# Two adaptively modulated transformer blocks with convolution, attention and feed-forward layers

A Trainium2 kernel in Tile, and a series of changes to it. Each change is traced through the code, then its result is given.

A Python list `items` fixes the order of weight tiles, raw rows, calls and phases, and `run_items` emits instructions from it. Weights are loaded by DMA into raw SBUF slots, split into a high and a low `F32R` half, and multiplied on TensorE into the two-slot `pmain` tiles of PSUM. Each finished unit runs a `done` callback, mostly ScalarE and VectorE work, which may append closures to the queue `bg`; each weight half then pops up to `pops` closures, and `flush` empties the queue. Tags with few slots (`k4` has two, `acc4` and each tag of `big` have one) are reused from stage to stage. Tile derives the semaphores and slot waits from the accesses, so correctness rests on the order in which the closures are emitted.

## The inputs

The reference program's inputs, by name, type and shape:

~~~text
x: float32 [1, 256, 2048]
c: float32 [1, 2048]
ada_w: float32 [1, 2048, 12288]
ada_b: float32 [1, 12288]
mix_pre_g: float32 [1, 2048]
mix_post_g: float32 [1, 2048]
w_in: float32 [1, 2048, 5120]
conv_w: float32 [1, 31, 1024]
conv_b: float32 [1, 1024]
conv_ln_g: float32 [1, 1024]
conv_ln_b: float32 [1, 1024]
w_out: float32 [1, 2048, 2048]
ffn_pre_g: float32 [1, 2048]
ffn_post_g: float32 [1, 2048]
w_gate: float32 [1, 2048, 5632]
w_up: float32 [1, 2048, 5632]
w_down: float32 [1, 5632, 2048]
c_2: float32 [1, 2048]
ctx_2: float32 [1, 256, 2048]
c_ctx_2: float32 [2048]
norm_mix_g_2: float32 [1, 2048]
norm_ffn_g_2: float32 [1, 2048]
w_ada_2: float32 [1, 2048, 12288]
b_ada_2: float32 [1, 12288]
na_w_qkv_2: float32 [1, 2048, 6144]
na_q_g_2: float32 [1, 128]
na_k_g_2: float32 [1, 128]
na_rpb_2: float32 [1, 16, 15, 31]
na_w_o_2: float32 [1, 2048, 2048]
gm_w_in_2: float32 [0, 2048, 8192]
gm_v_g_2: float32 [0, 4096]
gm_w_s_2: float32 [0, 16, 128, 128]
gm_b_s_2: float32 [0, 16, 128]
gm_w_out_2: float32 [0, 4096, 2048]
sc_w_in_2: float32 [0, 2048, 6144]
sc_conv_w_2: float32 [0, 3, 2048]
sc_w_out_2: float32 [0, 2048, 2048]
ffn_w_up_2: float32 [1, 2048, 11008]
ffn_conv_w_2: float32 [1, 3, 11008]
ffn_conv_b_2: float32 [1, 11008]
ffn_w_down_2: float32 [1, 5504, 2048]
~~~

## The kernel

This version passes the check below. Parts that the changes do not touch are left out, as marked.

~~~python
from collections import deque
from contextlib import ExitStack
import concourse.bass as bass
import concourse.tile as tile
from concourse import mybir
from concourse.masks import make_identity
from concourse._compat import with_exitstack
F32 = mybir.dt.float32
F32R = mybir.dt.float32r
AF = mybir.ActivationFunctionType
ALU = mybir.AluOpType
AX = mybir.AxisListType
PSUM = bass.MemoryType.PSUM
P = 128
D = 2048
KD = D // P
T = 256
SCALE = 128 ** -0.5
NEG = -1e30
RAW_BUFS = 4
HALF_BUFS = 4
class WTile:
    def __init__(self, src, nk, ncols, mm):
        self.src, self.nk, self.ncols, self.mm, self.pops = src, nk, ncols, mm, 1
        first = (nk + 1) // 2
        self.halves = [(0, first), (first, nk)] if nk > 1 else [(0, 1)]
class Raw:
    def __init__(self, src, fn, ncols=2048):
        self.src, self.fn, self.nk, self.ncols = src, fn, 2048 // ncols, ncols
        self.early = False
class Call:
    def __init__(self, fn):
        self.fn = fn
class Phase(Call):
    def __init__(self, name, fn):
        self.name, self.fn = name, fn
@with_exitstack
def blocks_kernel(ctx: ExitStack, tc: tile.TileContext, A, out):
    nc = tc.nc
    cpool = ctx.enter_context(tc.tile_pool(name="cpool", bufs=1))
    big = ctx.enter_context(tc.tile_pool(name="big", bufs=1))
    wpool = ctx.enter_context(tc.tile_pool(name="wpool", bufs=1))
    sp = ctx.enter_context(tc.tile_pool(name="sp", bufs=1))
    pmain = ctx.enter_context(tc.tile_pool(name="pmain", bufs=2, space=PSUM))
    paux = ctx.enter_context(tc.tile_pool(name="paux", bufs=1, space=PSUM))
    ctx.enter_context(tc.manual_schedule())
    uid = [0]
    def nm(s):
        uid[0] += 1
        return f"{s}_{uid[0]}"
    def bigt(tag, dt=F32, shape=(P, KD, T)):
        return big.tile(list(shape), dt, tag=tag, name=nm(tag))
    def st(tag, shape, bufs=1, dt=F32):
        return sp.tile(list(shape), dt, tag=tag, name=nm(tag), bufs=bufs)
    def aux():
        return paux.tile([P, 512], F32, tag="a", name=nm("a"), bufs=3)
    table = [None]
    def log_exp_table():
        if table[0] != AF.Exp:
            nc.scalar.preload_act_table_set("natural_log_exp_and_others")
            table[0] = AF.Exp
    def act(o, i, f=AF.Copy, scale=1.0, bias=None, **kw):
        if f in (AF.Ln, AF.Exp):
            log_exp_table()
        elif f in (AF.Silu, AF.Sigmoid):
            table[0] = f
        if bias is None:
            nc.scalar.activation(o, i, f, scale=scale, **kw)
        else:
            nc.scalar.activation(o, i, f, bias=bias, scale=scale, **kw)
    tt = nc.vector.tensor_tensor
    ts = nc.vector.tensor_scalar
    stt = nc.vector.scalar_tensor_tensor
    def split(hi, lo, src):
        act(hi, src)
        tt(lo, src, hi.bitcast(F32), ALU.subtract)
    ident = cpool.tile([P, P], F32, tag="ident", name="ident")
    make_identity(nc, ident)
    ones = cpool.tile([P, P], F32, tag="ones", name="ones")
    nc.vector.memset(ones, 1.0)
    eps6 = cpool.tile([P, 1], F32, tag="eps6", name="eps6")
    nc.vector.memset(eps6, 1e-6)
    eps5 = cpool.tile([P, 1], F32, tag="eps5", name="eps5")
    nc.vector.memset(eps5, 1e-5)
    cmask = cpool.tile([P, 3, P], F32, tag="cmask", name="cmask")
# ... lines 86 to 90 left out
    wmask = cpool.tile([P, 64], F32, tag="wmask", name="wmask")
# ... lines 92 to 100 left out
    def rev(ap):
        return bass.AP(ap.tensor, ap.offset + 63, [ap.ap[0], [64, ap.shape[1] // 64], [-1, 64]])
    def grid(ap):
        return ap.rearrange("p (g c) -> p g c", c=64)
    def rows(ap):
        return ap.rearrange("(n p) -> n p", p=P)
# ... lines 107 to 129 left out
    def load_cols(gi):
# ... lines 131 to 133 left out
        col = cpool.tile([P, n], F32, tag=f"vcol{gi}", name=f"vcol{gi}")
# ... lines 135 to 140 left out
    cact = cpool.tile([P, 3, KD], F32, tag="cact", name="cact")
    act(cact[:, 0, :], vec["c"], AF.Silu)
    qkv = sp.tile([P, 10, T], F32, tag="qkv", name="qkv")
# ... lines 144 to 147 left out
    conv_rate = [0]
    def wsrc(ap, k0, nk, c0, ncols):
        return ap[k0 * P:(k0 + nk) * P, c0:c0 + ncols].rearrange("(k p) c -> p k c", p=P)
    raw_slots = [(wpool.tile([P, 2048], F32, tag=f"raw{i}", name=f"raw{i}"), None) for i in range(RAW_BUFS)]
    def release(it):
        raw_slots.append(it.slot)
    def more_slots(tag):
        t = bigt(tag, shape=(P, 2, 2048))
        return [t[:, 0, :], t[:, 1, :]]
    def run_items():
# ... lines 158 to 176 left out
        def pump():
            while raws:
                it = raws[0]
                usable = [x for x in raw_slots if x[1] in (None, it.phase)]
                if not usable:
                    return
                raws.popleft()
                it.slot = usable[0]
                raw_slots.remove(it.slot)
                it.raw = it.slot[0][:, :it.nk * it.ncols]
                if it.nk > 1:
                    it.raw = it.raw.rearrange("p (k c) -> p k c", c=it.ncols)
                nc.sync.dma_start(out=it.raw, in_=it.src)
        def splits(upto):
            while state["split"] < upto and seq:
# ... lines 192 to 205 left out
                hi = wpool.tile([P, 1024], F32R, tag="hi", name=nm("hi"), bufs=HALF_BUFS)
                lo = wpool.tile([P, 1024], F32R, tag="lo", name=nm("lo"), bufs=HALF_BUFS)
                w = (b - a) * it.ncols
                hv = hi[:, :w].rearrange("p (k c) -> p k c", c=it.ncols)
                lv = lo[:, :w].rearrange("p (k c) -> p k c", c=it.ncols)
                split(hv, lv, it.raw[:, a:b, :] if it.nk > 1 else it.raw.unsqueeze(1))
                it.parts[h] = (hv, lv)
                if h == len(it.halves) - 1:
                    release(it)
                state["split"] += 1
            pump()
        for it in items:
            pump()
            if isinstance(it, Phase):
                raw_slots[:] = [x for x in raw_slots if x[1] is None] + [(t, it.name) for t in it.fn()]
            elif isinstance(it, Call):
                it.fn()
            elif isinstance(it, Raw) and it.early:
                if seq and seq[0][0] is it:
                    seq.popleft()
                    if not it.fn(it.raw):
                        release(it)
                    pump()
            elif isinstance(it, Raw):
                assert it.raw is not None
                if not it.fn(it.raw):
                    release(it)
                pump()
            else:
                for h in range(len(it.halves)):
                    n = it.h0 + h
                    splits(n + HALF_BUFS)
                    done = it.mm(it, h)
                    for j in ([n] if done is None else done):
                        free[j] = True
                    for _ in range(it.pops):
                        if bg:
                            bg.popleft()()
                    budget = conv_rate[0]
                    while conv_q and budget > 0:
                        cost, f = conv_q.popleft()
                        budget -= cost
                        f()
    class Unit:
        def __init__(self, done):
            self.ps, self.done, self.banks = None, done, set()
            self.left = 0
        def tile(self):
            if self.ps is None:
                self.ps = pmain.tile([P, 1024], F32, tag="m", name=nm("m"))
            return self.ps
        def mm(self, c0, w, lhsT, rhs, last):
            ps = self.tile()
            b = c0 // 512
            nc.tensor.matmul(ps[:, c0:c0 + w], lhsT, rhs, start=b not in self.banks,
                             stop=last, skip_group_check=True)
            self.banks.add(b)
        def finish(self):
            self.left -= 1
            if self.left == 0:
                self.done(self.ps)
    def feat_mms(u, hv, lv, ncols, klist, ktot, xs, cbase, part=None):
        nm_ = ncols // P
        steps = [(m, x) for x in klist for m in range(nm_)]
        if part:
            steps = [(m, x) for m in range(nm_) for x in klist]
        for n, (m, (a, kx, pos)) in enumerate(steps):
# ... lines 273 to 279 left out
            if part and last and m % 2 == 1:
                part(u.ps, m // 2)
    def feat_unit(groups, korder, xs, done, part=None):
        u = Unit(done)
        ktot = len(korder)
        tiles = []
        nk = min(2048 // groups[0][2], ktot)
        for kb in range(0, ktot, nk):
            ks = korder[kb:kb + nk]
            for ap, c0, ncols, cbase in groups:
                def mm(it, h, ks=ks, kb=kb, ncols=ncols, cbase=cbase):
                    a, b = it.halves[h]
                    hv, lv = it.parts[h]
                    feat_mms(u, hv, lv, ncols,
                             [(i - a, ks[i][1], kb + i) for i in range(a, b)],
                             ktot, xs(), cbase,
                             part if b + kb == ktot else None)
                    if h == len(it.halves) - 1:
                        u.finish()
                r = ks[0][0]
                assert [k[0] for k in ks] == list(range(r, r + len(ks)))
                tiles.append(WTile(wsrc(ap, r, len(ks), c0, ncols), len(ks), ncols, mm))
        u.left = len(tiles)
        return tiles
    def tok_unit(ap, c0, ncols, xs, done):
        u = Unit(done)
        nk = 2048 // ncols
        tiles = []
        for kb in range(0, KD, nk):
            def mm(it, h, kb=kb):
                a, b = it.halves[h]
                hv, lv = it.parts[h]
                for i in range(a, b):
                    k = kb + i
                    for xh, xl, t, col in xs():
                        tk = slice(t * P, (t + 1) * P)
                        u.mm(col, ncols, xh[:, k, tk], hv[:, i - a, :], False)
                        u.mm(col, ncols, xh[:, k, tk], lv[:, i - a, :], False)
                        u.mm(col, ncols, xl[:, k, tk], hv[:, i - a, :], k == KD - 1)
                if h == len(it.halves) - 1:
                    u.finish()
            tiles.append(WTile(wsrc(ap, kb, nk, c0, ncols), nk, ncols, mm))
        u.left = len(tiles)
        return tiles
    full = [(k, k) for k in range(KD)]
    def rsqrt(ps, scale, eps, shape, tag):
        n = shape[1]
        s = st(tag + "s", [P, 512])[:, :n]
        r = st(tag + "r", [P, 512])[:, :n]
        act(s, ps, AF.Ln, scale=scale, bias=eps[:, 0:1])
        act(r, s, AF.Exp, scale=-0.5)
        ts(ps, ps, scale, eps[:, 0:1], ALU.mult, ALU.add)
        tt(s, r, r, ALU.mult)
        stt(s, s, -0.5, ps, ALU.mult, ALU.mult)
        stt(r, s, 1.5, r, ALU.add, ALU.mult)
        return r
    mod1 = cpool.tile([P, 6, KD], F32, tag="mod1", name="mod1")
    mod2 = cpool.tile([P, 6, KD], F32, tag="mod2", name="mod2")
    modc = cpool.tile([P, 2, KD], F32, tag="modc", name="modc")
    def ada_tail(ps, dests):
        sb = st("adasb", [P, 512])
        act(sb, ps)
        def tail():
            pt = aux()
            for b in range(4):
                nc.tensor.transpose(pt[:, b * P:(b + 1) * P], sb[:, b * P:(b + 1) * P], ident)
            v = pt.rearrange("p (b j r) -> p j b r", b=4, j=4)
            for n, dst, bias in dests():
# ... lines 348 to 350 left out
    def ada_mms(ps, c, raw, start, stop):
        for j in range(4):
            nc.tensor.matmul(ps[32 * j:32 * j + 32, :], c, raw[:, 512 * j:512 * j + 512],
                             start=start, stop=stop)
# ... lines 355 to 362 left out
    def ada_vec(ap, chunk, col, dests):
        box = {}
        def step(it, raw, k):
            c = col(k)[:, 0:1]
            if k == 0:
                box["it"], box["acc"] = it, raw
                ts(raw, raw, c, None, ALU.mult)
                return True
            acc = box["acc"]
            for h in range(2):
                hs = slice(1024 * h, 1024 * h + 1024)
                stt(acc[:, hs], raw[:, hs], c, acc[:, hs], ALU.mult, ALU.add)
            if k == KD - 1:
                def total():
                    ps = paux.tile([P, 512], F32, tag="ada", name=nm("ada"), bufs=1)
                    ada_mms(ps, ones[:, 0:32], acc, True, True)
                    ada_tail(ps, dests)
                    release(box["it"])
                bg.append(total)
        return ada_items(ap, chunk, step)
    def ada_job(ap, chunk, cols, dests):
        box = {}
        def step(it, raw, k):
            if k == 0:
                box["ps"] = paux.tile([P, 512], F32, tag="ada", name=nm("ada"), bufs=1)
            ada_mms(box["ps"], cols(k), raw, k == 0, k == KD - 1)
            if k == KD - 1:
                ada_tail(box["ps"], dests)
        return ada_items(ap, chunk, step)
    def flush():
        while bg:
            bg.popleft()()
    def slot(*fns):
        def f():
            for g in fns:
                g()
        return f
    def col1(k):
        return cact[:, 0, k:k + 1].to_broadcast([P, 32])
    def col2(k):
        return cact[:, 1, k:k + 1].to_broadcast([P, 32])
    def col2c(k):
        return cpair[:, k].rearrange("p a b -> p (a b)")
    def b1(i):
        return vec["ada_b"][:, i * KD:(i + 1) * KD]
    def b2(i):
        return vec["b_ada_2"][:, i * KD:(i + 1) * KD]
    def scale_col(name, g, sc):
        t = cpool.tile([P, KD], F32, tag=name, name=name)
        stt(t, sc, 1.0, g, ALU.add, ALU.mult)
        return t
    def prod_col(name, a, b):
        t = cpool.tile([P, KD], F32, tag=name, name=name)
        tt(t, a, b, ALU.mult)
        return t
    cols = {}
    ada1 = A["ada_w"][0]
    xT = bigt("x")
    xs_tok = bigt("y", shape=(P, 2, D))
    xsT = bigt("mlo")
    box = {}
    def load_x(raw, i):
        sc = pmain.tile([P, 1024], F32, tag="m", name=nm("m"))
        ss = st("ss", [P, 2], bufs=2)
        for j in range(2):
            act(sc, raw[:, 1024 * j:1024 * j + 1024], AF.Square, accum_out=ss[:, j:j + 1])
        s1 = st("ss1", [P, 1], bufs=2)
        tt(s1, ss[:, 0:1], ss[:, 1:2], ALU.add)
        r = rsqrt(s1, 1.0 / D, eps6, [P, 1], "h")
        ts(xs_tok[:, i, :], raw, r, None, ALU.mult)
        tk = slice(i * P, (i + 1) * P)
        for src, dst in ((raw, xT), (xs_tok[:, i, :], xsT)):
            for q in range(2):
                ps = pmain.tile([P, 8, P], F32, tag="m", name=nm("m"))
                for j in range(8):
                    c = q * 8 + j
                    nc.tensor.transpose(ps[:, j, :], src[:, c * P:(c + 1) * P], ident)
                act(dst[:, q * 8:q * 8 + 8, tk], ps)
    for i in range(2):
        items.append(Raw(A["x"][0, i * P:(i + 1) * P, :], lambda raw, i=i: load_x(raw, i)))
    gq = cpool.tile([P, 1], F32, tag="gq", name="gq")
# ... lines 444 to 451 left out
    items.append(Call(other_cols))
    def modulated(src, hh, hl, a, b, k0, n):
        tmp = st("k4", [P, 1024], bufs=2)[:, :n * T].rearrange("p (a t) -> p a t", a=n)
        for i in range(n):
            k = k0 + i
            act(hh[:, k, :], src[:, i, :], AF.Identity, scale=a[:, k:k + 1], bias=b[:, k:k + 1])
            ts(tmp[:, i, :], src[:, i, :], a[:, k:k + 1], b[:, k:k + 1], ALU.mult, ALU.add)
        tt(hl[:, k0:k0 + n, :], tmp, hh[:, k0:k0 + n, :].bitcast(F32), ALU.subtract)
    def hx():
        return [(box["hh"], box["hl"], 0)]
    w_in = A["w_in"][0]
    NA = 6
    def start_entry():
        box["hh"], box["hl"] = bigt("hhi", F32R), bigt("hlo", F32R)
        box["a1"] = cpool.tile([P, KD], F32, tag="a1", name="a1")
        pm = [pmain.tile([P, 1024], F32, tag="m", name=nm("m")) for _ in range(2)]
        box["ag"] = [pm[i // 2][:, 512 * (i % 2):512 * (i % 2) + 512] for i in range(4)] + [aux(), aux()]
        box["tr"] = aux()
        box["ada"] = paux.tile([P, 512], F32, tag="ada", name=nm("ada"), bufs=1)
# ... lines 471 to 506 left out
    def entry_w(k):
        src = w_in[k * P:(k + 1) * P, 3072:5120].rearrange("p (x c) -> p x c", x=2)[:, :, 0:NA * P]
        return WTile(src, 2, NA * P, lambda it, h: entry_mm(it, h, k))
# ... lines 510 to 520 left out
    def cw(tap, n):
        t, o = ("conv_w0", tap) if tap < 16 else ("conv_w1", tap - 16)
        return vec[t][:, o * 8 + n:o * 8 + n + 1]
# ... lines 524 to 532 left out
        def total(i):
            ps = aux()
            for n in range(8):
                nc.tensor.matmul(ps[:, :T], ones, cv[:, i, n, :], start=n == 0, stop=n == 7)
            return ps[:, :T]
        def mean():
            b["mu"] = st("mu", [P, T])
            act(b["mu"], total(0), scale=1.0 / 1024)
        def center(q):
            n = slice(4 * q, 4 * q + 4)
            tt(cv[:, 0, n, :], cv[:, 0, n, :], wide(b["mu"]), ALU.subtract)
            act(cv[:, 1, n, :], cv[:, 0, n, :], AF.Square)
        def var():
            r = rsqrt(total(1), 1.0 / 1024, eps5, [P, T], "h")
            b["r"] = st("mu", [P, T])
            nc.vector.tensor_copy(b["r"], r)
# ... lines 549 to 556 left out
    def glu(n, ps):
        sg = st("k4", [P, 1024], bufs=2)[:, :T]
        act(sg, ps[:, T:2 * T], AF.Sigmoid)
        tt(box["cv"][:, 1, n, :], ps[:, :T], sg, ALU.mult)
    def conv(chunks):
        for tap in [30] + list(range(30)):
            for n in chunks:
                conv_q.append((1, lambda n=n, tap=tap: conv_tap(n, tap)))
    def ag_done(ps):
        for i in range(2):
            glu(NA + i, ps[:, 512 * i:512 * i + 512])
        conv(range(NA, 8))
        conv_q.extend((4, f) for f in ln_stages())
    def attn1_stages(hp):
        q, k, v = box["q1"], box["k1"], box["v1"]
        mh, ml = box["mh"], box["ml"]
# ... lines 573 to 611 left out
        return [s0, slot(e0, s1), slot(n0, e1), slot(t0, n1), slot(o0, t1), o1]
    def v1_done(hp):
        def f(ps):
            box["v1"] = qkv[:, 4:6, :]
            act(box["v1"], ps[:, :512].rearrange("p (a t) -> p a t", a=2))
            bg.extend(attn1_stages(hp))
        return f
    def qk1_done(ps):
        flush()
        box["q1"], box["k1"] = qkv[:, 0:2, :], qkv[:, 2:4, :]
        act(box["q1"], ps[:, :512].rearrange("p (a t) -> p a t", a=2), scale=SCALE)
        act(box["k1"], ps[:, 512:].rearrange("p (a t) -> p a t", a=2))
    def spread(work, extra, first=0):
        res, n = list(work[:first]), 0
        rest = work[first:]
        for i, w in enumerate(rest):
            res.append(w)
            while n < len(extra) * (i + 1) // len(rest):
                res.append(extra[n])
                n += 1
        return res
    def ssq(j, src):
        if j == 0:
            box["acc"] = st("acc4", [P, 1024])
            act(box["acc"], src, AF.Square)
            return
        sq = st("k4", [P, 1024], bufs=2)
        act(sq, src, AF.Square)
        acc = box["acc"]
        def add():
            tt(acc, acc, sq, ALU.add)
        bg.append(add)
        if j == 2:
            def fold():
                tt(acc[:, :512], acc[:, :512], acc[:, 512:], ALU.add)
                tt(acc[:, :T], acc[:, :T], acc[:, T:512], ALU.add)
            bg.append(fold)
    def ssq_part(b, src):
        if b == 0:
            flush()
            log_exp_table()
            box["tot"] = aux()
        tot = box["tot"][:, :T]
        sq = st("k4", [P, 1024], bufs=2)[:, :512]
        act(sq, src, AF.Square)
        if b == 0:
            nc.tensor.matmul(tot, ones, box["acc"][:, :T], start=True, stop=False)
        for i in range(2):
            nc.tensor.matmul(tot, ones, sq[:, i * T:(i + 1) * T], start=False, stop=b == 1 and i == 1)
    def inv_rms(ps):
        return rsqrt(ps, 1.0 / D, eps6, [P, T], "h")
    def wide(r, n=4):
        return r.unsqueeze(1).to_broadcast([P, n, T])
    def post_norm():
        r = inv_rms(box["tot"][:, :T])
        y, k = box["y"], 0
        ps = aux()[:, :T]
        for n in (4, 4, 4, 2, 1, 1):
            gs = slice(k, k + n)
            tt(y[:, gs, :], y[:, gs, :], wide(r, n), ALU.mult)
            tt(xT[:, gs, :], xT[:, gs, :], y[:, gs, :], ALU.add)
            act(y[:, gs, :], xT[:, gs, :], AF.Square)
            for i in range(k, k + n):
                nc.tensor.matmul(ps, ones, y[:, i, :], start=i == 0, stop=i == KD - 1)
            k += n
        return inv_rms(ps)
    def pre_norm(r, hh, hl, a, b):
        y, k = box["y"], 0
        for n in (1, 1, 2, 4, 4, 4):
            gs = slice(k, k + n)
            tt(y[:, gs, :], xT[:, gs, :], wide(r, n), ALU.mult)
            modulated(y[:, gs, :], hh, hl, a, b, k, n)
            k += n
    work = []
    work += feat_unit([(w_in, 3072 + NA * P, 256, lambda m: 512 * m),
                       (w_in, 4096 + NA * P, 256, lambda m: 512 * m + T)], full, hx, ag_done)
    def alloc_mix():
        box["mh"], box["ml"] = bigt("mhi", F32R), bigt("mlo", F32R)
    items.append(Phase("mix", lambda: []))
    items.append(Call(alloc_mix))
    for hp in range(4):
        c = 256 * hp
        work += feat_unit([(w_in, c, 256, lambda m: m * T),
                           (w_in, 1024 + c, 256, lambda m: 512 + m * T)], full, hx, qk1_done)
        work += tok_unit(w_in, 2048 + c, 256,
                         lambda: [(box["hh"], box["hl"], t, t * T) for t in range(2)], v1_done(hp))
    def mx():
        return [(box["mh"], box["ml"], 0)]
    def finish_mix():
        while conv_q:
            conv_q.popleft()[1]()
        conv_rate[0] = 0
    def with_gain(y, src, gain, k0, n):
        for i in range(n):
            act(y[:, k0 + i, :], src[:, i * T:(i + 1) * T], scale=gain[:, k0 + i:k0 + i + 1])
    def w_out_done(j):
        def f(ps):
            if j == 0:
                box["y"] = bigt("y")
                box["A1"] = prod_col("A1", mod1[:, 2, :], vec["mix_post_g"])
            ssq(j, ps)
            y, a = box["y"], box["A1"]
            bg.append(lambda: with_gain(y, ps, a, 4 * j, 4))
        return f
    def w_out_part(ps, b):
        ssq_part(b, ps[:, 512 * b:512 * b + 512])
        if b == 1:
            with_gain(box["y"], ps, box["A1"], 12, 4)
    w_out = A["w_out"][0]
    units = [feat_unit([(w_out, 512 * j, 512, lambda m: m * T)], full, mx,
                       w_out_done(j) if j < 3 else lambda ps: None, w_out_part if j == 3 else None)
             for j in range(4)]
    u0, u1 = units[0], units[1]
    u0[0].pops = u1[0].pops = 2
    work += [u0[0], u1[0], Call(flush), u0[1], u1[1], Call(finish_mix)] + u0[2:] + u1[2:] + units[2] + units[3]
    side = []
    side += ada_job(ada1, 2, col1, lambda: [(0, mod1[:, 2, :], b1(2))])
    side += ada_job(ada1, 4, col1, lambda: [(0, mod1[:, 4, :], b1(4))])
    side += ada_job(ada1, 3, col1, lambda: [(0, mod1[:, 3, :], b1(3))])
    items += spread(work, side)
    def to_ffn1():
        r = post_norm()
        flush()
        a = scale_col("a2", vec["ffn_pre_g"], mod1[:, 4, :])
        box["hh"], box["hl"] = bigt("hhi", F32R), bigt("hlo", F32R)
        pre_norm(r, box["hh"], box["hl"], a, mod1[:, 3, :])
    items.append(Call(to_ffn1))
    items.append(Phase("ffn1", lambda: more_slots("mlo")))
    def alloc_hidden(tag):
        t = bigt(tag, F32R)
        box["mh"], box["ml"] = t[:, 0:8, :], t[:, 8:16, :]
    w_gate, w_up, w_down = A["w_gate"][0], A["w_up"][0], A["w_down"][0]
    def up1_done(i, n):
        def f(ps):
            w = n * T
            sg = st("k4", [P, 1024], bufs=2)
            act(sg[:, :w], ps[:, :w], AF.Silu)
            tt(sg[:, :w], sg[:, :w], ps[:, 512:512 + w], ALU.mult)
            mh, ml = box["mh"], box["ml"]
            bg.append(lambda: split(mh[:, i:i + n, :], ml[:, i:i + n, :],
                                    sg[:, :w].rearrange("p (a t) -> p a t", a=n)))
        return f
    def down1_done(j, part):
        def f(ps):
            if part == 0 and j == 0:
                box["y"] = bigt("y")
            yv = box["y"][:, 4 * j:4 * j + 4, :]
            pv = ps.rearrange("p (a t) -> p a t", a=4)
            if part == 0:
                act(yv, pv)
            else:
                tt(yv, yv, pv, ALU.add)
            if part == 5:
                if j == 0:
                    box["A2"] = prod_col("A2", mod1[:, 5, :], vec["ffn_post_g"])
                yf, y, a = yv.rearrange("p a t -> p (a t)"), box["y"], box["A2"]
                ssq(j, yf)
                bg.append(lambda: with_gain(y, yf, a, 4 * j, 4))
        return f
    def down1_part(ps, b):
        y = box["y"]
        yf = y[:, 12 + 2 * b:14 + 2 * b, :].rearrange("p a t -> p (a t)")
        tt(yf, yf, ps[:, 512 * b:512 * b + 512], ALU.add)
        ssq_part(b, yf)
        if b == 1:
            with_gain(y, y[:, 12:16, :].rearrange("p a t -> p (a t)"), box["A2"], 12, 4)
    ada2 = A["w_ada_2"][0]
    side = ada_vec(ada1, 5, col1, lambda: [(0, mod1[:, 5, :], b1(5))])
    for ch in (0, 1):
        side += ada_job(ada2, ch, col2c, lambda ch=ch: [(0, mod2[:, ch, :], b2(ch)), (16, modc[:, ch, :], b2(ch))])
    side += ada_vec(ada2, 5, col2, lambda: [(0, mod2[:, 5, :], b2(5))])
    work = []
    for part, (c0, c1) in enumerate([(0, 6), (6, 12), (12, 20), (20, 28), (28, 36), (36, 44)]):
        work.append(Call(lambda: alloc_hidden("mhi")))
        for i in range(0, c1 - c0, 2):
            c = (c0 + i) * P
            work += feat_unit([(w_gate, c, 256, lambda m: m * T),
                               (w_up, c, 256, lambda m: 512 + m * T)], full, hx, up1_done(i, 2))
        if part == 5:
            items += spread(work, side)
            work = []
        for j in range(4):
            work += feat_unit([(w_down, 512 * j, 512, lambda m: m * T)],
                              [(c0 + i, i) for i in range(c1 - c0)], mx,
                              *((lambda ps: None, down1_part) if (part, j) == (5, 3)
                                else (down1_done(j, part),)))
    def ctx_start():
        flush()
        box["ac"] = scale_col("ac", vec["norm_mix_g"], modc[:, 1, :])
        box["ch"], box["cl"] = bigt("hhi", F32R), bigt("hlo", F32R)
        bg.extend(box["ctx0"])
    def ctx_load(it, raw, i):
# ... lines 804 to 806 left out
        def squares():
            b["ss"] = ss = st("ss", [P, 2], bufs=2)
            for j in range(2):
                sc = st("k4", [P, 1024], bufs=2)
                act(sc, raw[:, 1024 * j:1024 * j + 1024], AF.Square, accum_out=ss[:, j:j + 1])
        def norm():
            s1 = st("ss1", [P, 1], bufs=2)
            tt(s1, b["ss"][:, 0:1], b["ss"][:, 1:2], ALU.add)
            r = rsqrt(s1, 1.0 / D, eps6, [P, 1], "h")
            ts(rows_c, raw, r, None, ALU.mult)
            release(it)
        def chunks(q):
            gs = slice(4 * q, 4 * q + 4)
            ps = aux()
            for j in range(4):
                c = q * 4 + j
                nc.tensor.transpose(ps[:, j * P:(j + 1) * P], rows_c[:, c * P:(c + 1) * P], ident)
            pv = ps.rearrange("p (a t) -> p a t", a=4)
            b[q] = tmp = st("s1", [P, 512], bufs=3).rearrange("p (a t) -> p a t", a=4)
            tt(tmp, pv, box["ac"][:, gs].unsqueeze(2).to_broadcast([P, 4, P]), ALU.mult)
            tt(tmp, tmp, modc[:, 0, gs].unsqueeze(2).to_broadcast([P, 4, P]), ALU.add)
        def parts(q):
            gs = slice(4 * q, 4 * q + 4)
            split(box["ch"][:, gs, tk], box["cl"][:, gs, tk], b[q])
        rest = ([lambda: chunks(0)]
                + [slot(lambda q=q: parts(q), lambda q=q: chunks(q + 1)) for q in range(3)]
                + [lambda: parts(3)])
        bg.extend([squares, norm])
        if i == 0:
            box["ctx0"] = rest
        else:
            bg.extend(rest)
        return True
    extra = []
    for i in range(2):
        it = Raw(A["ctx_2"][0, i * P:(i + 1) * P, :], None)
        it.fn = lambda raw, i=i, it=it: ctx_load(it, raw, i)
        extra.append(it)
    items.insert(len(items) - 6, extra[0])
    items += [Call(ctx_start)] + work[:2] + extra[1:] + work[2:]
    w_qkv = A["na_w_qkv_2"][0]
    rpb = A["na_rpb_2"]
    def to_qkv():
        def pre():
            r = post_norm()
            a = scale_col("a3", vec["norm_mix_g"], mod2[:, 1, :])
            box["hh"], box["hl"] = bigt("mhi", F32R), bigt("mlo", F32R)
            pre_norm(r, box["hh"], box["hl"], a, mod2[:, 0, :])
            box["o"] = bigt("y")
        bg.append(pre)
        bg.append(lambda: load_bias(0))
    items.append(Phase("qkv", lambda: []))
    items.append(Call(to_qkv))
    def load_bias(hp):
        t = st("acc4", [P, 1024])[:, :768].rearrange("p (h e c) -> p h e c", h=2, e=6)
        for r in range(2):
            for h in range(2):
                src = bass.AP(rpb.tensor, ((2 * hp + h) * 15 + 5 - r) * 31 - 48,
                              [[1, 64], [31, 6], [1, 64]])
                nc.gpsimd.dma_start(out=t[64 * r:64 * r + 64, h], in_=src)
        nc.gpsimd.tensor_tensor(t, t, wmask.unsqueeze(1).unsqueeze(1).to_broadcast([P, 2, 6, 64]), ALU.add)
        box["bias"] = t
    kn = qkv[:, 2:6, :].rearrange("p (h a) t -> p h (a t)", h=2)
    vn = qkv[:, 6:10, :]
    qn = qkv[:, 0:2, :]
    def head_norm(sq, src, gain, dst, order=grid):
        ps = aux()
        nc.tensor.matmul(ps, ones, sq, start=True, stop=True)
        r = rsqrt(ps, 1.0 / P, eps6, [P, 512], "h")
        stt(order(dst), grid(src), gain, grid(r), ALU.mult, ALU.mult)
    def k2_done(ps):
        sq = st("k4", [P, 1024], bufs=2)
        act(sq, ps, AF.Square)
        pos = bg.index(box["kfree"]) + 1 if box.get("kfree") in bg else 0
        for j in (1, 0):
            js = slice(512 * j, 512 * j + 512)
            bg.insert(pos, lambda j=j, js=js: head_norm(sq[:, js], ps[:, js], vec["na_k_g"], kn[:, j, :]))
    def v2_done(ps):
        flush()
        act(vn, ps.rearrange("p (a t) -> p a t", a=4))
    def q2_done(hp):
        def f(ps):
            sq = st("k4", [P, 1024], bufs=2)
            act(sq[:, :512], ps[:, :512], AF.Square)
            bg.append(lambda: head_norm(sq[:, :512], ps[:, :512], gq, qn.rearrange("p a t -> p (a t)"), rev))
            bg.extend(attn2_stages(hp))
        return f
    def attn2_stages(hp):
# ... lines 895 to 911 left out
        def n(j, i):
            mx = b["m", j, i]
            nc.vector.reciprocal(mx[:, 1:2], mx[:, 1:2])
            ts(b[j, i], b[j, i], mx[:, 1:2], None, ALU.mult)
# ... lines 916 to 922 left out
        def o(j):
# ... lines 924 to 927 left out
            h = 2 * hp + j
            if hp < 7:
                act(rev(out_[:, h, :]), grid(ps[:, :T]))
            else:
                split(rev(box["mh"][:, h, :]), rev(box["ml"][:, h, :]), grid(ps[:, :T]))
        blocks = [(0, 0), (0, 1), (1, 0), (1, 1)]
        res = []
        for x in range(8):
            fns = []
            if x - 4 in (1, 3):
                fns.append(lambda j=(x - 4) // 2: o(j))
            for f, d in ((t, 3), (n, 2), (e, 1), (s, 0)):
                if 0 <= x - d < 4:
                    fns.append(lambda f=f, k=blocks[x - d]: f(*k))
            res.append(slot(*fns))
        box["kfree"] = res[3]
        return res
    def lat_ctx():
        return [(box["hh"], box["hl"], 0), (box["ch"], box["cl"], T)]
    def lat_ctx_tok():
        return [(box["hh"], box["hl"], 0, 0), (box["hh"], box["hl"], 1, T),
                (box["ch"], box["cl"], 0, 2 * T), (box["ch"], box["cl"], 1, 3 * T)]
    def first_k_unit(c0):
        u = Unit(k2_done)
        tiles = []
        def mm(it, h):
            me = tiles.index(it)
            hv, lv = it.parts[h]
            def go(it, h, xs):
                a, b = it.halves[h]
                hv, lv = it.parts[h]
                k0 = 8 * tiles.index(it)
                feat_mms(u, hv, lv, 256, [(i - a, k0 + i, k0 + i) for i in range(a, b)], KD, xs,
                         lambda m: m * 512)
            go(it, h, [(box["ch"], box["cl"], T)])
            if me == 1 and h == 1:
                flush()
                for t_ in tiles:
                    for h_ in range(2):
                        go(t_, h_, [(box["hh"], box["hl"], 0)])
                u.left = 1
                u.finish()
                return [tiles[0].h0 + i for i in range(4)]
            return []
# ... lines 972 to 974 left out
    def start_o():
        box["mh"], box["ml"] = bigt("hhi", F32R), bigt("hlo", F32R)
        for g in range(4):
            gs = slice(4 * g, min(4 * g + 4, 14))
            split(box["mh"][:, gs, :], box["ml"][:, gs, :], box["o"][:, gs, :])
    side = deque()
    for ch in (2, 4, 3):
        side.extend(ada_vec(ada2, ch, col2, lambda ch=ch: [(0, mod2[:, ch, :], b2(ch))]))
    for hp in range(8):
        c = 256 * hp
        if hp == 0:
            k_tiles = first_k_unit(2048)
        else:
            k_tiles = feat_unit([(w_qkv, 2048 + c, 256, lambda m: m * 512)], full, lat_ctx, k2_done)
        v_tiles = tok_unit(w_qkv, 4096 + c, 256, lat_ctx_tok, v2_done)
        for t in v_tiles:
            t.pops = 2
        q_tiles = feat_unit([(w_qkv, c, 256, lambda m: m * T)], full, hx, q2_done(hp))
        for t, n in zip(k_tiles + v_tiles + q_tiles, (2, 2, 0, 1, 1, 1) if hp else (0,) * 6):
            if hp == 7 and t is q_tiles[0]:
                items.append(Call(start_o))
            items.append(t)
            for _ in range(n):
                if side:
                    items.append(side.popleft())
    def w_o_done(j):
        def f(ps):
            for m in range(4):
                k = 4 * j + m
                stt(xT[:, k, :], ps[:, m * T:(m + 1) * T], mod2[:, 2, k:k + 1], xT[:, k, :], ALU.mult, ALU.add)
            ssq(j, xT[:, 4 * j:4 * j + 4, :].rearrange("p a t -> p (a t)"))
        return f
    def w_o_part(ps, b):
        for m in (2 * b, 2 * b + 1):
            k = 12 + m
            stt(xT[:, k, :], ps[:, m * T:(m + 1) * T], mod2[:, 2, k:k + 1], xT[:, k, :], ALU.mult, ALU.add)
        ssq_part(b, xT[:, 12 + 2 * b:14 + 2 * b, :].rearrange("p a t -> p (a t)"))
    w_o = A["na_w_o_2"][0]
    units = [feat_unit([(w_o, 512 * j, 512, lambda m: m * T)], full, mx,
                       *((w_o_done(j),) if j < 3 else (lambda ps: None, w_o_part)))
             for j in range(4)]
    for a_, b_ in zip(units[0], units[1]):
        items += [a_, b_]
    items += units[2] + units[3]
    def to_ffn2():
        r = inv_rms(box["tot"][:, :T])
        flush()
        a = scale_col("a4", vec["norm_ffn_g"], mod2[:, 4, :])
        box["hh"], box["hl"] = bigt("mhi", F32R), bigt("mlo", F32R)
        box["y"] = bigt("y")
        pre_norm(r, box["hh"], box["hl"], a, mod2[:, 3, :])
    items.append(Call(to_ffn2))
    items.append(Phase("ffn2", lambda: more_slots("hlo")))
    w_up2, w_down2 = A["ffn_w_up_2"][0], A["ffn_w_down_2"][0]
    FC = 43
    def up2_done(c, i, n):
        def f(ps):
            z = st("k4", [P, 1024], bufs=2).rearrange("p (a t) -> p a t", a=4)
            for g in range(2):
                for m in range(n):
                    ch = g * FC + c + m
                    q = 2 * g + m
                    zq, pq = z[:, q, :], ps[:, q * T:(q + 1) * T]
                    act(zq, pq, AF.Identity, scale=vec["fcw1"][:, ch:ch + 1], bias=vec["fcb"][:, ch:ch + 1])
                    stt(zq[:, 1:], pq[:, :T - 1], vec["fcw0"][:, ch:ch + 1], zq[:, 1:], ALU.mult, ALU.add)
                    stt(zq[:, :T - 1], pq[:, 1:], vec["fcw2"][:, ch:ch + 1], zq[:, :T - 1], ALU.mult, ALU.add)
            mh, ml = box["mh"], box["ml"]
            def gate():
                act(z[:, 0:n, :], z[:, 0:n, :], AF.Silu)
                tt(z[:, 0:n, :], z[:, 0:n, :], z[:, 2:2 + n, :], ALU.mult)
            bg.append(gate)
            bg.append(lambda: split(mh[:, i:i + n, :], ml[:, i:i + n, :], z[:, 0:n, :]))
        return f
    def store_out(k0, n):
        w = n * P
        ob = st("k4", [P, 1024], bufs=2)[:, :2 * w].rearrange("p (b c) -> p b c", b=2)
        for b in range(2):
            ps = aux()[:, :w]
            for m in range(n):
                nc.tensor.transpose(ps[:, m * P:(m + 1) * P], xT[:, k0 + m, b * P:(b + 1) * P], ident)
            act(ob[:, b, :], ps)
            nc.sync.dma_start(out=out[0, b * P:(b + 1) * P, k0 * P:k0 * P + w], in_=ob[:, b, :])
    def down2_done(j, part):
        def f(ps):
            for m in range(4):
                k = 4 * j + m
                stt(xT[:, k, :], ps[:, m * T:(m + 1) * T], mod2[:, 5, k:k + 1], xT[:, k, :], ALU.mult, ALU.add)
            if part == 5:
                bg.append(lambda: store_out(4 * j, 4))
        return f
    def down2_part(ps, b):
        for m in (2 * b, 2 * b + 1):
            k = 12 + m
            stt(xT[:, k, :], ps[:, m * T:(m + 1) * T], mod2[:, 5, k:k + 1], xT[:, k, :], ALU.mult, ALU.add)
        store_out(12 + 2 * b, 2)
    for part, (c0, c1) in enumerate([(0, 8), (8, 16), (16, 24), (24, 32), (32, 38), (38, 43)]):
        items.append(Call(lambda: alloc_hidden("hhi")))
        work = []
        for i in range(0, c1 - c0, 2):
            n = min(2, c1 - c0 - i)
            c = (c0 + i) * P
            work += feat_unit([(w_up2, c, n * P, lambda m: m * T),
                               (w_up2, FC * P + c, n * P, lambda m: 512 + m * T)],
                              full, hx, up2_done(c0 + i, i, n))
        items += work
        for j in range(4):
            items += feat_unit([(w_down2, 512 * j, 512, lambda m: m * T)],
                               [(c0 + i, i) for i in range(c1 - c0)], mx,
                               *((lambda ps: None, down2_part) if (part, j) == (5, 3)
                                 else (down2_done(j, part),)))
    items.append(Call(flush))
    run_items()
_INS = ["x", "c", "ada_w", "ada_b", "mix_pre_g", "mix_post_g", "w_in", "conv_w", "conv_b", "conv_ln_g",
# ... lines 1088 to 1090 left out
def kernel(**inputs):
# ... lines 1092 to 1096 left out
    for name in _INS:
        a = np.ascontiguousarray(inputs[name])
        arrays[f"in_{name}_dram"] = a
        args[name] = nc.dram_tensor(f"in_{name}_dram", a.shape, mybir.dt.from_np(a.dtype),
                                    kind="ExternalInput").ap()
    out = nc.dram_tensor("out_0_dram", (1, T, D), F32, kind="ExternalOutput").ap()
# ... lines 1103 to 1107 left out
~~~

## The check

Each version is built for the chip and then run in the instruction-level simulator with its race detector on. The run must end, and the outputs must be finite and agree with the reference within bounds. A version can fail by a data race (a PSUM bank conflict among them), a semaphore race, a deadlock, NaN or inf, wrong values, a read of memory that it has not written, or a refusal by the build. The simulator fills memory that was never written with NaN and refuses most reads of bytes that still belong to an earlier tile. Tile gives a tile its slot at its first write; tiles of one tag take their slots in the order in which the code first writes them, while other ready work may be reordered; a deadlock over slots is found when the kernel is built.

## Change 1, to the kernel above

~~~diff
--- before.py
+++ after.py
@@ -822,7 +822,7 @@
                 c = q * 4 + j
                 nc.tensor.transpose(ps[:, j * P:(j + 1) * P], rows_c[:, c * P:(c + 1) * P], ident)
             pv = ps.rearrange("p (a t) -> p a t", a=4)
-            b[q] = tmp = st("s1", [P, 512], bufs=3).rearrange("p (a t) -> p a t", a=4)
+            b[q] = tmp = st("k4", [P, 1024], bufs=2)[:, :512].rearrange("p (a t) -> p a t", a=4)
             tt(tmp, pv, box["ac"][:, gs].unsqueeze(2).to_broadcast([P, 4, P]), ALU.mult)
             tt(tmp, tmp, modc[:, 0, gs].unsqueeze(2).to_broadcast([P, 4, P]), ALU.add)
         def parts(q):
~~~

The change takes the `tmp` tile of `chunks` in `ctx_load` from tag `k4`, which has two slots, instead of tag `s1`, which has three. Two things are to be checked: whether `parts(q)` has read `b[q]` before a later tile needs its slot, and whether each `sq` that `ssq` writes during the last down units finds a `k4` slot whose readers are emitted earlier.

Each later chunk is emitted as `parts(q)` followed by `chunks(q + 1)`, so a chunk's tile has its readers emitted before the next chunk's tile. The chunks alone hold one `k4` slot at a time.

Each of the last down units has four halves with one pop each. The second `ctx_load` queues its closures after unit 0. Unit 1 pops `parts(3)`, the gain, `squares` and `norm`; in its last half `ssq(1, ...)` writes a `sq`, whose reader `add` goes behind the five chunk closures. Unit 2's first three halves pop up to `chunks(2)`, so `b[2]` fills the second slot. Its fourth half calls `ssq(2, ...)` before popping `parts(2)`.

That `Square` on ScalarE waits for a `k4` slot. `b[2]` is freed by `parts(2)`, whose `act(hi, src)` is written after the `Square`; under `tc.manual_schedule()` it stands behind it in a queue which the Trainium skill's PSUM page calls strict FIFO. The first `sq` is freed by `add` on VectorE, behind the subtract of `parts(2)`, which needs that `hi`. Neither slot returns, and `acc4` stays held too: deadlock.

Verdict: it deadlocks.

Result: the version deadlocked.

~~~text
DeadlockException: Deadlock detected!
Tile acc4_1135_13619 (needed by I-13620, InstDMACopy from kernel.py::866) is waiting for a slot of tag 'acc4' of pool 'sp' (bufs=1); all of that tag's slots are held by acc4_1069_13006.
Tile k4_1103_13303 (needed by I-13304, InstActivation from kernel.py::68) is waiting for a slot of tag 'k4' of pool 'sp' (bufs=2); all of that tag's slots are held by k4_1084_13144, k4_1100_13271.
If the tiles on a line above must be live at the same time, raise bufs= for their tag or give some of them another tag.
  line 1103, in kernel: with tile.TileContext(nc) as tc:
~~~

## Change 2, to the kernel above

This one passes the check and is taken as given; a later change starts from it.

~~~diff
--- before.py
+++ after.py
@@ -322,14 +322,18 @@
         u.left = len(tiles)
         return tiles
     full = [(k, k) for k in range(KD)]
-    def rsqrt(ps, scale, eps, shape, tag):
+    def rsqrt(ps, scale, eps, shape, tag, on_act=False):
         n = shape[1]
         s = st(tag + "s", [P, 512])[:, :n]
         r = st(tag + "r", [P, 512])[:, :n]
         act(s, ps, AF.Ln, scale=scale, bias=eps[:, 0:1])
         act(r, s, AF.Exp, scale=-0.5)
-        ts(ps, ps, scale, eps[:, 0:1], ALU.mult, ALU.add)
-        tt(s, r, r, ALU.mult)
+        if on_act:
+            act(ps, ps, AF.Identity, scale=scale, bias=eps[:, 0:1])
+            act(s, r, AF.Square)
+        else:
+            ts(ps, ps, scale, eps[:, 0:1], ALU.mult, ALU.add)
+            tt(s, r, r, ALU.mult)
         stt(s, s, -0.5, ps, ALU.mult, ALU.mult)
         stt(r, s, 1.5, r, ALU.add, ALU.mult)
         return r
@@ -420,7 +424,7 @@
     xT = bigt("x")
     xs_tok = bigt("y", shape=(P, 2, D))
     xsT = bigt("mlo")
-    box = {}
+    box = {"x": xT}
     def load_x(raw, i):
         sc = pmain.tile([P, 1024], F32, tag="m", name=nm("m"))
         ss = st("ss", [P, 2], bufs=2)
~~~

## Change 3, on top of change 2

This one passes the check and is taken as given; a later change starts from it.

~~~diff
--- before.py
+++ after.py
@@ -1005,14 +1005,14 @@
         def f(ps):
             for m in range(4):
                 k = 4 * j + m
-                stt(xT[:, k, :], ps[:, m * T:(m + 1) * T], mod2[:, 2, k:k + 1], xT[:, k, :], ALU.mult, ALU.add)
-            ssq(j, xT[:, 4 * j:4 * j + 4, :].rearrange("p a t -> p (a t)"))
+                stt(box["x"][:, k, :], ps[:, m * T:(m + 1) * T], mod2[:, 2, k:k + 1], box["x"][:, k, :], ALU.mult, ALU.add)
+            ssq(j, box["x"][:, 4 * j:4 * j + 4, :].rearrange("p a t -> p (a t)"))
         return f
     def w_o_part(ps, b):
         for m in (2 * b, 2 * b + 1):
             k = 12 + m
-            stt(xT[:, k, :], ps[:, m * T:(m + 1) * T], mod2[:, 2, k:k + 1], xT[:, k, :], ALU.mult, ALU.add)
-        ssq_part(b, xT[:, 12 + 2 * b:14 + 2 * b, :].rearrange("p a t -> p (a t)"))
+            stt(box["x"][:, k, :], ps[:, m * T:(m + 1) * T], mod2[:, 2, k:k + 1], box["x"][:, k, :], ALU.mult, ALU.add)
+        ssq_part(b, box["x"][:, 12 + 2 * b:14 + 2 * b, :].rearrange("p a t -> p (a t)"))
     w_o = A["na_w_o_2"][0]
     units = [feat_unit([(w_o, 512 * j, 512, lambda m: m * T)], full, mx,
                        *((w_o_done(j),) if j < 3 else (lambda ps: None, w_o_part)))
~~~

## Change 4, to the kernel above

~~~diff
--- before.py
+++ after.py
@@ -990,13 +990,12 @@
         for t in v_tiles:
             t.pops = 2
         q_tiles = feat_unit([(w_qkv, c, 256, lambda m: m * T)], full, hx, q2_done(hp))
-        for t, n in zip(k_tiles + v_tiles + q_tiles, (2, 2, 0, 1, 1, 1) if hp else (0,) * 6):
+        for t, n in zip(k_tiles + v_tiles + q_tiles, (2, 2, 0, 1, 1, 0)):
             if hp == 7 and t is q_tiles[0]:
                 items.append(Call(start_o))
             items.append(t)
             for _ in range(n):
-                if side:
-                    items.append(side.popleft())
+                items.append(side.popleft())
     def w_o_done(j):
         def f(ps):
             for m in range(4):
@@ -1067,6 +1066,7 @@
             k = 12 + m
             stt(xT[:, k, :], ps[:, m * T:(m + 1) * T], mod2[:, 5, k:k + 1], xT[:, k, :], ALU.mult, ALU.add)
         store_out(12 + 2 * b, 2)
+    side = ada_vec(ada2, 5, col2, lambda: [(0, mod2[:, 5, :], b2(5))])
     for part, (c0, c1) in enumerate([(0, 8), (8, 16), (16, 24), (24, 32), (32, 38), (38, 43)]):
         items.append(Call(lambda: alloc_hidden("hhi")))
         work = []
@@ -1076,7 +1076,8 @@
             work += feat_unit([(w_up2, c, n * P, lambda m: m * T),
                                (w_up2, FC * P + c, n * P, lambda m: 512 + m * T)],
                               full, hx, up2_done(c0 + i, i, n))
-        items += work
+        items += spread(work, side[:len(side) // (2 - part)]) if part < 2 else work
+        side = side[len(side) // 2:] if part == 0 else side
         for j in range(4):
             items += feat_unit([(w_down2, 512 * j, 512, lambda m: m * T)],
                                [(c0 + i, i) for i in range(c1 - c0)], mx,
~~~

The change spreads `side` over all eight head pairs with an unguarded `popleft`, and adds an `ada_vec` job for chunk 5 of `ada2` to the second FFN. Two things are to be checked: whether the `popleft` calls number exactly the items in `side`, and whether `mod2[:, 5, :]` holds the right values at every `down2_done` read, before and after that job writes it.

The tuple `(2, 2, 0, 1, 1, 0)` sums to 6 and is zipped with two k, two v and two q tiles, so eight pairs make 48 `popleft` calls. `side` is extended three times by `ada_vec`, whose `step` counts 16 values of `k`, so it holds 48 items. The last call empties it, after `q_tiles[0]` of pair 7. Chunks 4 and 3 are read in `to_ffn2` after its `flush()`, and chunk 2's sixteenth step falls in pair 2, well before `w_o_done`.

The first FFN keeps `side += ada_vec(ada2, 5, ...)`, and `flush()` in `ctx_start` empties `bg` after its last step. `mod2[:, 5, :]` is thus filled before the second FFN. The new job has its own `box`, runs 8 steps in part 0 and 8 in part 1, and holds its accumulator slot until `total`. It uses the same weight chunk, `col2`, bias and step order, so it stores equal values. Tile orders that store after earlier reads and before later ones, so every `down2_done` reads the right gate.

Verdict: it passes the check.

Result: the version passed the check.

## Change 5, on top of change 3

~~~diff
--- before.py
+++ after.py
@@ -21,7 +21,7 @@
 HALF_BUFS = 4
 class WTile:
     def __init__(self, src, nk, ncols, mm):
-        self.src, self.nk, self.ncols, self.mm, self.pops = src, nk, ncols, mm, 1
+        self.src, self.nk, self.ncols, self.mm, self.pops = src, nk, ncols, mm, (1, 1)
         first = (nk + 1) // 2
         self.halves = [(0, first), (first, nk)] if nk > 1 else [(0, 1)]
 class Raw:
@@ -42,6 +42,7 @@
     wpool = ctx.enter_context(tc.tile_pool(name="wpool", bufs=1))
     sp = ctx.enter_context(tc.tile_pool(name="sp", bufs=1))
     pmain = ctx.enter_context(tc.tile_pool(name="pmain", bufs=2, space=PSUM))
+    dram = ctx.enter_context(tc.tile_pool(name="dram", bufs=1, space=bass.MemoryType.DRAM))
     paux = ctx.enter_context(tc.tile_pool(name="paux", bufs=1, space=PSUM))
     ctx.enter_context(tc.manual_schedule())
     uid = [0]
@@ -217,7 +218,8 @@
         for it in items:
             pump()
             if isinstance(it, Phase):
-                raw_slots[:] = [x for x in raw_slots if x[1] is None] + [(t, it.name) for t in it.fn()]
+                new = [(t, it.name) for t in it.fn()]
+                raw_slots[:] = [x for x in raw_slots if x[1] is None] + new
             elif isinstance(it, Call):
                 it.fn()
             elif isinstance(it, Raw) and it.early:
@@ -238,7 +240,7 @@
                     done = it.mm(it, h)
                     for j in ([n] if done is None else done):
                         free[j] = True
-                    for _ in range(it.pops):
+                    for _ in range(it.pops[h]):
                         if bg:
                             bg.popleft()()
                     budget = conv_rate[0]
@@ -673,8 +675,8 @@
         for n in (4, 4, 4, 2, 1, 1):
             gs = slice(k, k + n)
             tt(y[:, gs, :], y[:, gs, :], wide(r, n), ALU.mult)
-            tt(xT[:, gs, :], xT[:, gs, :], y[:, gs, :], ALU.add)
-            act(y[:, gs, :], xT[:, gs, :], AF.Square)
+            tt(box["x"][:, gs, :], box["x"][:, gs, :], y[:, gs, :], ALU.add)
+            act(y[:, gs, :], box["x"][:, gs, :], AF.Square)
             for i in range(k, k + n):
                 nc.tensor.matmul(ps, ones, y[:, i, :], start=i == 0, stop=i == KD - 1)
             k += n
@@ -683,7 +685,7 @@
         y, k = box["y"], 0
         for n in (1, 1, 2, 4, 4, 4):
             gs = slice(k, k + n)
-            tt(y[:, gs, :], xT[:, gs, :], wide(r, n), ALU.mult)
+            tt(y[:, gs, :], box["x"][:, gs, :], wide(r, n), ALU.mult)
             modulated(y[:, gs, :], hh, hl, a, b, k, n)
             k += n
     work = []
@@ -726,7 +728,7 @@
                        w_out_done(j) if j < 3 else lambda ps: None, w_out_part if j == 3 else None)
              for j in range(4)]
     u0, u1 = units[0], units[1]
-    u0[0].pops = u1[0].pops = 2
+    u0[0].pops = u1[0].pops = (2, 2)
     work += [u0[0], u1[0], Call(flush), u0[1], u1[1], Call(finish_mix)] + u0[2:] + u1[2:] + units[2] + units[3]
     side = []
     side += ada_job(ada1, 2, col1, lambda: [(0, mod1[:, 2, :], b1(2))])
@@ -857,6 +859,8 @@
             box["hh"], box["hl"] = bigt("mhi", F32R), bigt("mlo", F32R)
             pre_norm(r, box["hh"], box["hl"], a, mod2[:, 0, :])
             box["o"] = bigt("y")
+            box["saved"] = dram.tile([P, KD, T], F32, tag="saved", name="saved")
+            nc.gpsimd.dma_start(out=box["saved"], in_=box["x"])
         bg.append(pre)
         bg.append(lambda: load_bias(0))
     items.append(Phase("qkv", lambda: []))
@@ -991,16 +995,23 @@
         else:
             k_tiles = feat_unit([(w_qkv, 2048 + c, 256, lambda m: m * 512)], full, lat_ctx, k2_done)
         v_tiles = tok_unit(w_qkv, 4096 + c, 256, lat_ctx_tok, v2_done)
-        for t in v_tiles:
-            t.pops = 2
+        v_tiles[0].pops = (2, 1)
         q_tiles = feat_unit([(w_qkv, c, 256, lambda m: m * T)], full, hx, q2_done(hp))
-        for t, n in zip(k_tiles + v_tiles + q_tiles, (2, 2, 0, 1, 1, 1) if hp else (0,) * 6):
+        for t, n in zip(k_tiles + v_tiles + q_tiles, (2, 2, 0, 2, 0, 0) if hp else (0, 0, 2, 2, 1, 1)):
             if hp == 7 and t is q_tiles[0]:
                 items.append(Call(start_o))
             items.append(t)
             for _ in range(n):
                 if side:
                     items.append(side.popleft())
+        if hp == 0:
+            items.append(Phase("heads", lambda: more_slots("x")))
+    def restore_x():
+        flush()
+        box["x"] = bigt("x")
+        nc.gpsimd.dma_start(out=box["x"], in_=box["saved"])
+        return []
+    items.append(Phase("w_o", restore_x))
     def w_o_done(j):
         def f(ps):
             for m in range(4):
@@ -1055,21 +1066,21 @@
         for b in range(2):
             ps = aux()[:, :w]
             for m in range(n):
-                nc.tensor.transpose(ps[:, m * P:(m + 1) * P], xT[:, k0 + m, b * P:(b + 1) * P], ident)
+                nc.tensor.transpose(ps[:, m * P:(m + 1) * P], box["x"][:, k0 + m, b * P:(b + 1) * P], ident)
             act(ob[:, b, :], ps)
             nc.sync.dma_start(out=out[0, b * P:(b + 1) * P, k0 * P:k0 * P + w], in_=ob[:, b, :])
     def down2_done(j, part):
         def f(ps):
             for m in range(4):
                 k = 4 * j + m
-                stt(xT[:, k, :], ps[:, m * T:(m + 1) * T], mod2[:, 5, k:k + 1], xT[:, k, :], ALU.mult, ALU.add)
+                stt(box["x"][:, k, :], ps[:, m * T:(m + 1) * T], mod2[:, 5, k:k + 1], box["x"][:, k, :], ALU.mult, ALU.add)
             if part == 5:
                 bg.append(lambda: store_out(4 * j, 4))
         return f
     def down2_part(ps, b):
         for m in (2 * b, 2 * b + 1):
             k = 12 + m
-            stt(xT[:, k, :], ps[:, m * T:(m + 1) * T], mod2[:, 5, k:k + 1], xT[:, k, :], ALU.mult, ALU.add)
+            stt(box["x"][:, k, :], ps[:, m * T:(m + 1) * T], mod2[:, 5, k:k + 1], box["x"][:, k, :], ALU.mult, ALU.add)
         store_out(12 + 2 * b, 2)
     for part, (c0, c1) in enumerate([(0, 8), (8, 16), (16, 24), (24, 32), (32, 38), (38, 43)]):
         items.append(Call(lambda: alloc_hidden("hhi")))
~~~

The change saves `box["x"]` to DRAM, lends tag `x` as raw slots during the later head pairs, reloads it in `restore_x`, and sets `pops` per half. Two things are to be checked: whether all uses of the old `x` tile, the save included, precede the first raw load into its bytes, and whether all reads of the `heads` slots, `ada_vec` accumulators included, are emitted before `restore_x` writes.

`pre` runs both norms on `box["x"]` and then issues the save to `box["saved"]`. `first_k_unit` calls `flush()` in pair 0's fourth k half, so `pre` is emitted by then, while `Phase("heads", ...)` follows all six tiles of that pair. No use of the old tile is emitted after it: `w_o_done`, `pre_norm`, `down2_done` and `store_out` look `box["x"]` up after `restore_x`. Tag `x` has one slot, so the first raw load waits until the old tile's accesses, the save included, are done. Its 2 × 2048 floats equal 16 × 256.

`pump` gives a `heads` slot only to an item of that phase. Such a tile's `split` precedes its `mm`. The `side` counts are 6 + 7 × 6 = 48 = 3 × 16, so every `ada_vec` step runs before `Phase("w_o", ...)`. An accumulator waits for `total`, and `restore_x` begins with `flush()`, which emits any pending one. `new` is computed before the filter, so a permanent slot released there survives. Tile makes the reload wait for the slot's readers and for the save. The smaller `pops` of the v tiles leave more closures to `v2_done`, whose `flush()` still emits them before `vn` is written.

Verdict: it passes the check.

Result: the version passed the check.
